# A change to a kernel

A Trainium2 kernel in raw Bass for eight cores. Each change is traced through the code before it is run; then its result is given, and at the end why.

## The inputs

From the reference program:

~~~python
D_MODEL = 1024
BATCH = 32
SEQ = 256
DEPTH = 2
DEC_BATCH = 4
DEC_SEQ = 1024
PAST_LEN = 512
GRID_W = 64
QUERY_BLOCK = 128
ROPE_THETA = 10000.0
EPS = 1e-6
DIFF_HEADS = 4
DIFF_QK = 32
DIFF_V = 64
GQA_HEADS = 4
GQA_KV_HEADS = 2
GQA_HEAD_DIM = 64
SSM_WIDTH = 256
SSM_GROUP = 16
SSM_GROUPS = SSM_WIDTH // SSM_GROUP
SSM_STATE = 64
MLA_HEADS = 4
MLA_Q_RANK = 192
MLA_KV_RANK = 128
MLA_NOPE = 64
MLA_ROPE = 32
MLA_V = 64
MIX_WIDTH = DIFF_HEADS * DIFF_V + GQA_HEADS * GQA_HEAD_DIM + SSM_WIDTH + MLA_HEADS * MLA_V
IN_SIZES = (DIFF_HEADS * 2 * DIFF_QK, DIFF_HEADS * 2 * DIFF_QK, DIFF_HEADS * DIFF_V,
            GQA_HEADS * GQA_HEAD_DIM, GQA_KV_HEADS * GQA_HEAD_DIM, GQA_KV_HEADS * GQA_HEAD_DIM,
            SSM_WIDTH, MLA_Q_RANK, MLA_KV_RANK, MLA_ROPE)
IN_COLS = sum(IN_SIZES)
D_FF = 4 * D_MODEL
N_MOD = 6
F32 = jnp.float32
def setup_inputs(seed: int = 0) -> dict:
    key = jax.random.key(seed)
    ks = iter(jax.random.split(key, 64))
    L, G, P, C = DEPTH, SSM_GROUPS, SSM_STATE, SSM_GROUP
    def nrm(shape, scale=1.0):
        return jax.random.normal(next(ks), shape, F32) * scale
    def gain(shape):
        return 1.0 + nrm(shape, 0.02)
    return {
        'x_prompt': nrm((BATCH, SEQ, D_MODEL)),
        'x_sample': nrm((DEC_BATCH, DEC_SEQ, D_MODEL)),
        'cache_diff_k': nrm((DEC_BATCH, L, PAST_LEN, DIFF_HEADS, 2 * DIFF_QK)),
        'cache_diff_v': nrm((DEC_BATCH, L, PAST_LEN, DIFF_HEADS, DIFF_V)),
        'cache_gqa_k': nrm((DEC_BATCH, L, PAST_LEN, GQA_KV_HEADS, GQA_HEAD_DIM)),
        'cache_gqa_v': nrm((DEC_BATCH, L, PAST_LEN, GQA_KV_HEADS, GQA_HEAD_DIM)),
        'cache_mla_ckv': nrm((DEC_BATCH, L, PAST_LEN, MLA_KV_RANK)),
        'cache_mla_krope': nrm((DEC_BATCH, L, PAST_LEN, MLA_ROPE)),
        'state_ssm_re': nrm((DEC_BATCH, L, 2, G, P), 0.3),
        'state_ssm_im': nrm((DEC_BATCH, L, 2, G, P), 0.3),
        'c': nrm((DEC_BATCH, D_MODEL)),
        'c_ctx': nrm((D_MODEL,)),
        'norm1_g': gain((L, D_MODEL)),
        'norm2_g': gain((L, D_MODEL)),
        'w_ada': nrm((L, D_MODEL, N_MOD * D_MODEL), 0.5 * D_MODEL ** -0.5),
        'b_ada': nrm((L, N_MOD * D_MODEL), 0.02),
        'w_in': nrm((L, D_MODEL, IN_COLS), D_MODEL ** -0.5),
        'w_out': nrm((L, MIX_WIDTH, D_MODEL), MIX_WIDTH ** -0.5),
        'diff_lq1': nrm((L, DIFF_QK), 0.1),
        'diff_lk1': nrm((L, DIFF_QK), 0.1),
        'diff_lq2': nrm((L, DIFF_QK), 0.1),
        'diff_lk2': nrm((L, DIFF_QK), 0.1),
        'diff_subln_g': gain((L, DIFF_V)),
        'gqa_qn_g': gain((L, GQA_HEAD_DIM)),
        'gqa_kn_g': gain((L, GQA_HEAD_DIM)),
        'ssm_a_re': -0.5 + nrm((L, 2, G, P), 0.01),
        'ssm_a_im': math.pi * jnp.arange(P, dtype=F32) + nrm((L, 2, G, P), 0.01),
        'ssm_log_dt': jax.random.uniform(next(ks), (L, 2, G), F32, math.log(1e-3), math.log(1e-1)),
        'ssm_b_re': nrm((L, 2, G, P, C), (2 * C) ** -0.5),
        'ssm_b_im': nrm((L, 2, G, P, C), (2 * C) ** -0.5),
        'ssm_c_re': nrm((L, 2, G, C, P), (2 * P) ** -0.5),
        'ssm_c_im': nrm((L, 2, G, C, P), (2 * P) ** -0.5),
        'ssm_d': nrm((L, SSM_WIDTH)),
        'ssm_w_glu': nrm((L, SSM_WIDTH, 2 * SSM_WIDTH), SSM_WIDTH ** -0.5),
        'mla_qn_g': gain((L, MLA_Q_RANK)),
        'mla_kvn_g': gain((L, MLA_KV_RANK)),
        'mla_w_uq': nrm((L, MLA_Q_RANK, MLA_HEADS * (MLA_NOPE + MLA_ROPE)), MLA_Q_RANK ** -0.5),
        'mla_w_ukv': nrm((L, MLA_KV_RANK, MLA_HEADS * (MLA_NOPE + MLA_V)), MLA_KV_RANK ** -0.5),
        'mlp_w1': nrm((L, D_MODEL, D_FF), D_MODEL ** -0.5),
        'mlp_w2': nrm((L, D_FF, D_MODEL), D_FF ** -0.5),
        'final_norm_g': gain((D_MODEL,)),
    }
~~~

## The kernel

This version passes the check below. Parts that the changes do not touch are left out, as marked.

~~~python
import math
import numpy as np
import concourse.bass as bass
import concourse.mybir as mybir
from concourse.bass_utils import run_bass_kernel_spmd
F32 = mybir.dt.float32
BF16 = mybir.dt.bfloat16
AF = mybir.ActivationFunctionType
ALU = mybir.AluOpType
AX = mybir.AxisListType
MUL, ADD, SUB, MAX, MIN = ALU.mult, ALU.add, ALU.subtract, ALU.max, ALU.min
D = 1024
EPS = 1e-6
TWO_PI = 2.0 * math.pi
MAGIC = 12582912.0
TURN = 6.283185
LAM_INIT = [0.8 - 0.6 * math.exp(-0.3 * l) for l in range(2)]
SC_D, SC_G, SC_M = 32 ** -0.5, 64 ** -0.5, 96 ** -0.5
GELU_A = 2.0 * math.sqrt(2.0 / math.pi)
SET_EXP = "natural_log_exp_and_others"
SET_SIN = "trig_and_small"
C_N1, C_N2, C_ADA, C_KVN, C_QN, C_GK, C_GQ, C_SUB, C_ALL = 0, 8, 16, 64, 65, 67, 68, 69, 70
TILES = ("dk0", "dk1", "gk", "ckv", "cq6", "cq7", "gq0", "gq1", "dq0", "dq1")
RING = 4
class Count:
    def __init__(self, nc, name, book, step=1):
        self.sem = nc.alloc_semaphore(name)
        self.name = name
        self.step = step
        self.value = 0
        self.at = book.setdefault(name, {})
        self.asked = book.setdefault("asked", {})
    def mark(self, key):
        self.value += self.step
        self.at[key] = self.value
        return self.sem, self.step
    def of(self, key):
        self.asked[(self.name, key)] = 1
        return self.sem, self.at.get(key, 1)
class Seen:
    def __init__(self):
        self.value = {}
    def new(self, *pairs):
        out = []
        for count, key in pairs:
            sem, val = count.of(key)
            if self.value.get(count.name, 0) < val:
                self.value[count.name] = val
                out.append((sem, val))
        return out
NORMS = {("n1", 0): 0, ("n2", 0): 1, ("n1", 1): 2, ("n2", 1): 3, ("fin", 1): 4}
def nrm_no(tag, l, g, c):
    return NORMS[(tag, l)] * 24 + g * 8 + c
# ... lines 54 to 69 left out
    def put(slot, stage, t, g):
        out.append((slot, rank[stage], stage, t, g))
# ... lines 72 to 107 left out
        elif t in ("gk", "gq0", "gq1"):
# ... lines 109 to 129 left out
HEADS = {("diff", p, j): (dict(e=4 * p + j, o=4 * p + 2 + j, ke=2 * p, ko=2 * p + 1, v=p, sc=SC_D), ("d", p, j))
         for p in range(2) for j in range(2)}
HEADS.update({("gqa", i): (dict(e=8 + 2 * i, o=9 + 2 * i, ke=4 + i, ko=4 + i, v=2 + i, sc=SC_G), ("m", 2 + i, 0)) for i in range(2)})
HEADS.update({("mla", i): (dict(e=12 + 2 * i, o=13 + 2 * i, ke=6 + 2 * i, ko=7 + 2 * i, v=4 + i, sc=SC_M), ("m", 6 + i, 0))
              for i in range(2)})
HEAD_ORDER = [("mla", 0), ("mla", 1), ("diff", 0, 0), ("diff", 0, 1), ("diff", 1, 0), ("diff", 1, 1), ("gqa", 0), ("gqa", 1)]
def attention_units():
    out = []
    for n in range(16):
        out.append((n // 8,) + HEADS[HEAD_ORDER[n % 8]])
        if n % 2:
            out.append((2,) + HEADS[HEAD_ORDER[n // 2]])
    return out
UNITS = attention_units()
STEPS = [(u, k) for u, (g, _, _) in enumerate(UNITS) for k in range(12 if g < 2 else 2)]
LAST = {u: i for i, (u, k) in enumerate(STEPS)}
LAST_LATENT = max(i for i, (u, k) in enumerate(STEPS) if UNITS[u][2][1] >= 6)
def pair_of(u):
    g, _, dst = UNITS[u]
    first = u if dst[2] == 0 else max(v for v in range(u) if UNITS[v][0] == g and UNITS[v][2] == ("d", dst[1], 0))
    same = [v for v in range(first) if UNITS[v][2][0] == "d" and UNITS[v][2][2] == 1 and (UNITS[v][0] == 2) == (g == 2)]
    before = [v for v in range(u) if UNITS[v][2][0] == "d" and UNITS[v][2][2] == 1]
    return first, (same[-1] if same else None), (before[-1] if before else None)
def attention_work(ada):
    work = {}
    def put(name, engine, length, after, rank):
        work[name] = (engine, length, after, rank)
    for u, (g, _, dst) in enumerate(UNITS):
        pre = [("pv", LAST[u])]
        if u >= 2:
            pre += [("un", u - 2)] + ([("dif", u - 2)] if UNITS[u - 2][2][0] == "d" and UNITS[u - 2][2][2] == 1 else [])
        put(("ce", u), "dve", 1.4, pre, 0)
        put(("co", u), "dve", 1.4, [("ce", u)], 0)
        put(("ral", u), "act", 0.66, [("co", u)], 1)
        put(("rae", u), "act", 0.64, [("ral", u)], 1)
        end = [("rae", u)]
        if dst[0] == "m":
            put(("un", u), "pool", 1.45, end, 1)
            continue
        first, same, before = pair_of(u)
        if dst[2] == 0:
            put(("un", u), "pool", 1.45, end + ([("dout", same)] if same is not None else []), 1)
            continue
        put(("un", u), "pool", 1.45, end + [("un", first)], 1)
        put(("dif", u), "dve", 0.75, [("un", u)], 2)
        put(("dsq", u), "dve", 0.69, [("dif", u)] + ([("dsum", before)] if before is not None else []), 2)
        put(("dsum", u), "pe", 0.25, [("dsq", u)] + ([("dout", before)] if before is not None else []), 1)
        put(("drl", u), "act", 0.7, [("dsum", u)], 0)
        put(("dre", u), "act", 0.64, [("drl", u)], 0)
        put(("dout", u), "dve", 0.75, [("dre", u)], 2)
    for gp in range(8):
        old = [("HP", gp - 1, 0), ("HP", gp - 1, 1), ("yg", gp - 1), ("scan", gp - 1, 1), ("y", gp - 1, 1)] if gp else []
        put(("dec", gp), "dve", 0.65, old[3:4], 2)
        for d in range(2):
            put(("S", gp, d), "pe", 0.55, [("prm", gp)] + old[d:d + 1], 1)
            put(("T", gp, d), "dve", 1.3, [("S", gp, d)], 0)
            put(("W", gp, d), "pool", 1.05, [("T", gp, d)], 0)
# ... lines 187 to 218 left out
GAP = 0.2
FREES = dict(S="T", y="ys", dsum="drl", z2="z2c", z1="zout", ada="adac")
def attention_orders(ada):
# ... lines 222 to 227 left out
    main = [("score", 0), ("score", 1)]
    for i in range(len(STEPS)):
        main += ([("score", i + 2)] if i + 2 < len(STEPS) else []) + [("pv", i)]
    exps = [("exp", i) for i in range(len(STEPS))]
    aside = {"pe": True, "act": True}
    bank = None
    def end_of(x):
        if x in ended:
            return ended[x]
        if x[0] == "prm":
            return max(end_of(("y", x[1] - 2, 1)), end_of(("HT", x[1] - 2, 1)), end_of(("yg", x[1] - 3)) if x[1] > 2 else 0.0) + 8.0
        if x[0] == "ygT":
            return end_of(("yg", 7)) + 23.0
        if x[0] == "tile":
            return end_of(("adai", x[1])) + 6.0
        return never
    def start_of(x):
# ... lines 245 to 248 left out
        elif x[0] == "pv":
            u, k = STEPS[x[1]]
            after = [("exp", x[1])]
            if k == 0 and u:
                after += [("ce", u - 1)] + ([("co", u - 2)] if u > 1 else [])
        else:
            after = work[x][2]
        return max([end_of(y) + GAP for y in after], default=0.0)
    def bank_free(x, now):
        if bank is None or x == ("y", bank[1], 1):
            return True
        return end_of(bank) + GAP <= now
# ... lines 261 to 292 left out
BUILD = ["ld", "dt", "adt", "arg", "mag", "red", "sin", "pow", "cf", "gin"]
# ... lines 294 to 296 left out
def build_program():
    book = {}
    _emit(book)
    nc = _emit(book)
    for name, key in book["asked"]:
        assert key in book[name], (name, key)
    return nc
def _emit(book):
    nc = bass.Bass("TRN2", target_bir_lowering=False, dynamic_dma_scratch_size=4096)
    pe, act, dve, pool, sp = nc.tensor, nc.scalar, nc.vector, nc.gpsimd, nc.sync
    sPE, sACT, sDVE, sPOOL, sSP = Seen(), Seen(), Seen(), Seen(), Seen()
    def din(name, shape):
        return nc.dram_tensor(name, list(shape), F32, kind="ExternalInput").ap()
    def dout(name, shape):
        return nc.dram_tensor(name, list(shape), F32, kind="ExternalOutput").ap()
# ... lines 312 to 352 left out
    xpark = nc.dram_tensor("xpark", [128, 3, 8, 512], F32).ap()
    u_dr = nc.dram_tensor("u_dr", [2, 2, 128, 8, 192], BF16).ap()
    y_dr = nc.dram_tensor("y_dr", [2, 2, 128, 8, 192], BF16).ap()
    prm_dr = nc.dram_tensor("prm_dr", [2, 8, 128, 2048], BF16).ap()
    tab_dr = nc.dram_tensor("tab_dr", [2, 8, 128, 2, 2, 192], F32).ap()
    def sb(name, shape, dt):
        return nc.alloc_sbuf_tensor(name, list(shape), dt)
# ... lines 360 to 362 left out
    Hr = sb("Hr", [128, 8 * 1536], BF16)
    Xr = sb("Xr", [128, 3 * 8 * 512], F32)
    Ur = sb("Ur", [128, 2 * 1536], BF16)
    Nr = sb("Nr", [128, 2048], F32)
# ... lines 367 to 386 left out
    Ht = Hr[:, :].rearrange("p (c n) -> p c n", c=8)
    Xt = Xr[:, :].rearrange("p (g c n) -> p g c n", g=3, c=8)
    def f32v(t, off, n):
        return t[:, off // 4: off // 4 + n]
    def bfx(off, n):
        return Xr[:, off // 4: off // 4 + n // 2].bitcast(BF16)
    sqn = [Nr[:, i * 256:(i + 1) * 256].bitcast(BF16) for i in range(2)]
    tn = [Nr[:, 512 + i * 512: 1024 + i * 512] for i in range(2)]
# ... lines 395 to 406 left out
    wo = [Kr[:, 12288 + i * 1024: 12288 + (i + 1) * 1024].rearrange("p (c n) -> p c n", c=8) for i in range(8)]
    rope = Xr[:, 0:4096].rearrange("p (r n) -> p r n", r=4)
    ring = [bfx(16384 + i * 2048, 1024).rearrange("p (c n) -> p c n", c=8) for i in range(RING)]
    sqi = [bfx(24576 + i * 1024, 512) for i in range(3)]
    ri = [f32v(Xr, 27648 + i * 2048, 512) for i in range(2)]
    ckvp = bfx(31744, 512)
    ti = [[bfx(32768 + i * 2048 + k * 1024, 512) for k in range(2)] for i in range(2)]
    zi = [f32v(Xr, 36864 + i * 2048, 512) for i in range(2)]
    raw = [f32v(Xr, 40960 + i * 2048, 512) for i in range(2)]
    cqn = [bfx(45056 + i * 1024, 512) for i in range(2)]
    ckvn = [bfx(47104 + i * 1024, 512) for i in range(2)]
    prm = [bfx(i * 7168, 2048) for i in range(2)]
    tab = [f32v(Xr, i * 7168 + 4096, 768).rearrange("p (d r n) -> p d r n", d=2, r=2) for i in range(2)]
    Ug = bfx(16384, 3072).rearrange("p (g n) -> p g n", g=16)
    ygT = bfx(16384, 3072).rearrange("p (i s k) -> p i s k", i=2, s=8)
    yraw = f32v(Xr, 47104, 384).rearrange("p (r n) -> p r n", r=2)
    yt = sb("yt_sb", [128, 2, 192], F32)[:, :, :]
    wk = [[f32v(Xr, 22528 + d * 4608 + i * 1536, 384).rearrange("p (r n) -> p r n", r=2) for i in range(3)]
          for d in range(2)]
    glu_t = [f32v(Xr, 22528 + i * 2048, 512) for i in range(2)]
    HP = [bfx(14336 + d * 768, 384).rearrange("p (r n) -> p r n", r=2) for d in range(2)]
    pT = [bfx(32768 + i * 2048, 1024) for i in range(3)]
    Db = [f32v(Xr, 38912, 512), Ur[:, 2048:3072].bitcast(F32)]
    Ob = [f32v(Xr, 40960, 512), f32v(Xr, 45056, 512)]
    O1[0] = f32v(Xr, 43008, 512)
    dsq = Nr[:, 1792:2048].bitcast(BF16)
    aT = Kr[:, 0:12288].rearrange("p (j n) -> p j n", j=8)
    wbuf = [Vr[:, i * 4096:(i + 1) * 4096] for i in range(4)]
    rl = [Vr[:, 16384 + i * 512: 16384 + (i + 1) * 512] for i in range(4)]
    def qf(off, n):
        return Qr[:, off // 2: off // 2 + 2 * n].bitcast(F32)
    def qb(off, n):
        return Qr[:, off // 2: off // 2 + n]
    b_sa = qf(0, 48).rearrange("p (r q) -> p r q", r=3)
    b_B = qf(192, 512).rearrange("p (r q c) -> p r q c", r=2, q=16)
    b_C = qf(2240, 512).rearrange("p (r q c) -> p r q c", r=2, q=16)
    b_e = qf(4288, 384).rearrange("p (a q s) -> p a q s", a=3, q=16)
    b_mag = qf(5824, 384)
    b_k = qf(7360, 129)
    b_pw = qf(7876, 768).rearrange("p (r a q s) -> p r a q s", r=2, a=3, q=16)
    b_Bb = qf(10948, 512).rearrange("p (r q c) -> p r q c", r=2, q=16)
    b_cf = qf(12996, 256).rearrange("p (n q) -> p n q", n=16)
    b_id = qf(14020, 128)
    b_tri = qf(14532, 256).rearrange("p (d n) -> p d n", d=2)
    b_sd = qf(15556, 16)
    NT = 384 + 2064
    b_trig = [Kr[:, 0:4 * NT].bitcast(F32).rearrange("p (r n) -> p r n", r=2), qf(15620, 2 * NT).rearrange("p (r n) -> p r n", r=2)]
    b_tab = [t[:, :, 384:NT].rearrange("p r (q k) -> p r q k", q=16) for t in b_trig]
    def quad(off):
        return qf(off, 512).rearrange("p (q s c) -> p q s c", q=4, s=8)
# ... lines 457 to 465 left out
    PP = [nc.alloc_psum_tensor(f"pp{b}", [128, 1024], F32) for b in range(4)]
    def bank(b):
        return PP[b // 2][:, (b % 2) * 512:(b % 2) * 512 + 512]
    hold = {b: [] for b in range(8)}
    def C(name, step=1):
        return Count(nc, name, book, step)
    pe_ada, pe_nrm, pe_in, pe_sec, pe_sc, pe_pv_c, pe_ax = [C("pe_" + n) for n in
                                                          ("ada", "nrm", "in", "sec", "sc", "pv", "ax")]
    pe_op, pe_w1, pe_w2, pe_sb = [C("pe_" + n) for n in ("op", "w1", "w2", "sb")]
    a_set, a_sq, a_r, a_h, a_in, a_ex, a_un, a_ax, a_rl, a_sb = [C("a_" + n) for n in
                                                                 ("set", "sq", "r", "h", "in", "ex", "un", "ax", "rl", "sb")]
    v_set, v_ada, v_t, v_h, v_in, v_un, v_ax, v_op, v_w1, v_w2, v_sb = [
        C("v_" + n) for n in ("set", "ada", "t", "h", "in", "un", "ax", "op", "w1", "w2", "sb")]
    g_set, g_vone, g_un, g_ax, g_sb = [C("g_" + n) for n in ("set", "vone", "un", "ax", "sb")]
# ... lines 480 to 493 left out
    def x_ready(tag, l, g, c):
        if tag == "n1" and l == 0:
            return (d_x[g], ("in", 0))
        if tag == "n2":
            return (v_op, (l, g, c))
        return (v_w2, (l - 1 if tag == "n1" else l, 3, g, c))
    def sq_buf(tag, l, c):
        return sq0[c] if (tag, l) == ("n1", 0) else sqn[c % 2]
    def r_buf(tag, l, g):
        return Nr[:, 0:512] if (tag, l, g) == ("n1", 0, 1) else rn
    def act_sq(tag, l, g, c):
        n = nrm_no(tag, l, g, c)
        first = (tag, l) == ("n1", 0)
        for w in sACT.new(x_ready(tag, l, g, c)):
            act.wait_ge(*w)
        if not first or g:
            for w in sACT.new((pe_nrm, n - 8 if first else n - 2)):
                act.wait_ge(*w)
        if tag == "n2" and g == 0 and c == 0:
            for w in sACT.new((d_fin, l)):
                act.wait_ge(*w)
        act.activation(out=sq_buf(tag, l, c), in_=Xt[:, g, c, :], func=AF.Square).then_inc(*a_sq.mark(n))
    def pe_sum(tag, l, g, c):
        n = nrm_no(tag, l, g, c)
        for w in sPE.new((a_sq, n), *(hold[7] if c == 0 else [])):
            pe.wait_ge(*w)
        pe.matmul(bank(7), lhsT=ones, rhs=sq_buf(tag, l, c), start=(c == 0), stop=(c == 7)).then_inc(*pe_nrm.mark(n))
        hold[7] = [(a_r, ("ln", n - c))]
# ... lines 522 to 536 left out
    BEFORE = {}
    def on_act(tag, l):
        return (tag, l) == ("n1", 0)
    def h_done(tag, l, g, c=7):
        return (a_h if on_act(tag, l) else v_h, nrm_no(tag, l, g, c))
# ... lines 542 to 547 left out
        def scaled(c):
            dve.scalar_tensor_tensor(out=tn[c % 2], in0=Xt[:, g, c, :], scalar=mod[:, l, j0 + 8 + c, cd:cd + 1],
                                     in1=r_buf(tag, l, g), op0=MUL, op1=MUL).then_inc(*v_t.mark(n0 + c))
        def shifted(c):
            for w in sDVE.new((v_t, n0 + c)):
                dve.wait_ge(*w)
            dve.tensor_scalar(Ht[:, c, g * 512:(g + 1) * 512], tn[c % 2], mod[:, l, j0 + c, cd:cd + 1], None,
                              op0=ADD).then_inc(*v_h.mark(n0 + c))
# ... lines 556 to 576 left out
    def act_h(tag, l, g):
        n0 = nrm_no(tag, l, g, 0)
        cd = 0 if g < 2 else 1
        j0 = 0 if tag == "n1" else 24
        for c in range(8):
            for w in sACT.new((v_t, n0 + c)):
                act.wait_ge(*w)
            act.activation(out=Ht[:, c, g * 512:(g + 1) * 512], in_=tn[c % 2], func=AF.Identity,
                           bias=mod[:, l, j0 + c, cd:cd + 1]).then_inc(*a_h.mark(n0 + c))
    def dve_fin(g):
        n0 = nrm_no("fin", 1, g, 0)
        for w in sDVE.new((a_r, ("r", n0))):
            dve.wait_ge(*w)
        for c in range(8):
            dve.scalar_tensor_tensor(out=Xt[:, g, c, :], in0=Xt[:, g, c, :], scalar=gfin[:, c:c + 1], in1=rn,
                                     op0=MUL, op1=MUL).then_inc(*v_t.mark(n0 + c))
    ADA = [[(0, n) for n in range(16, 48)] + [(1, n) for n in range(16)], [(1, n) for n in range(16, 48)]]
    def pe_ada_tile(w_tile, ps, first):
        for kc in range(8):
            ins = pe.matmul(ps, lhsT=w_tile(kc), rhs=csT[:, kc, :], start=(first and kc == 0), stop=(kc == 7),
                            skip_group_check=True)
        return ins
    def dve_scale(l, which):
        j = 8 if which == 0 else 32
        g0 = C_N1 if which == 0 else C_N2
        dve.scalar_tensor_tensor(out=mod[:, l, j:j + 8, :], in0=mod[:, l, j:j + 8, :], scalar=1.0,
                                 in1=cols[:, l, g0:g0 + 8].unsqueeze(2).to_broadcast([128, 8, 2]), op0=ADD,
                                 op1=MUL).then_inc(*v_ada.mark(("s", l, which)))
    def pw(r, a, j):
        return b_pw[:, r, a, 4 * j:4 * j + 4, :].unsqueeze(3).to_broadcast([128, 4, 8, 16])
    def bc(t, r, j):
        return t[:, r, 4 * j:4 * j + 4, :].unsqueeze(2).to_broadcast([128, 4, 8, 16])
    def sp_build(l, st):
        if st == "ld":
# ... lines 611 to 613 left out
            sp.dma_start(out=b_sa, in_=sa_d[l]).then_inc(*d_sa.mark((l, 0)))
            sp.dma_start(out=b_e.rearrange("p a q s -> p (a q s)"), in_=expo_d.to_broadcast([128, 384])).then_inc(*d_sa.mark((l, 1)))
            sp.dma_start(out=b_k, in_=kidx_d.to_broadcast([128, 129])).then_inc(*d_sa.mark((l, 2)))
            sp.dma_start(out=b_B, in_=sb_d[l]).then_inc(*d_bld.mark((l, 0)))
            sp.dma_start(out=b_C, in_=sc_d[l]).then_inc(*d_bld.mark((l, 1)))
# ... lines 619 to 663 left out
    def dve_build(l, st):
        for _ in dve_pieces(l, st):
            pass
    def dve_pieces(l, st):
        def chain(ins, key):
            ins.then_inc(*v_sb.mark((l, key)))
            return (v_sb, (l, key))
        def tt(key, out, a, b, op):
            return chain(dve.tensor_tensor(out=out, in0=a, in1=b, op=op), key)
# ... lines 673 to 863 left out
        def done(ins, key):
            key = (l, key) if isinstance(key, str) else (l,) + key
            ins.then_inc(*g_sb.mark(key))
            for w in sPOOL.new((g_sb, key)):
                pool.wait_ge(*w)
# ... lines 869 to 879 left out
            def half(t, g):
                return t[64 * g:64 * g + 64].rearrange("p q s c -> p q (s c)")
# ... lines 882 to 900 left out
    ORDER = inproj_order()
    EVS = ("EVKR", "EVN20", "EVN31", "EVR", "EVK20", "EVK31", "EVV01", "EVV23", "EV")
    QUERIES = ("cq", "gq0", "gq1", "dq0", "dq1")
    ON_DVE = ("EVR", "EVKR", "EVV01", "EVV23")
    def ev_on_dve(stage, t):
        return stage in ON_DVE or (stage == "EV" and t == "dq1")
    SECS = ("ONES", "COMB", "KCOMB", "UQR", "UQ20", "UQ31", "UCOMB", "UK20", "UK31", "UV01", "UV23")
    BANK = {}
# ... lines 909 to 911 left out
        elif s[0] in SECS:
            BANK[s] = 4 + sum(k[0] in SECS for k in BANK) % 4
    SQNO = {}
# ... lines 915 to 918 left out
    RNO, TNO, ZNO, WNO = {}, {}, {}, {}
# ... lines 920 to 928 left out
    SQAT = {v: k for k, v in SQNO.items()}
    RAT, TAT, ZAT, WAT = [{v: k for k, v in t.items()} for t in (RNO, TNO, ZNO, WNO)]
    LASTSEC = [s for s in ORDER if s[0] in SECS][-1]
    LASTM = [s for s in ORDER if s[0] == "M"][-1]
    LASTV = [s for s in ORDER if s[0] in ("N", "CAST", "T", "T0", "UT") or ev_on_dve(s[0], s[1])][-1]
    LASTA = [s for s in ORDER if s[0] in ("SQ", "RAW", "R") or (s[0] in EVS and not ev_on_dve(s[0], s[1]) and not (s[1] == "gk" and s[2] == 2))][-1]
    def VOUT(l):
        return [(d_vst[k], (l, 8 + k)) for k in range(4)]
    def kcols(g):
        return slice(0, 512) if g == 3 else slice(512 + g * 512, 1024 + g * 512)
    def src_bank(stage, t, g):
        if t == "cq":
            return BANK[({"EVR": "UCOMB" if g < 2 else "UQR", "UT": "UQR", "EVN20": "UQ20", "EVN31": "UQ31"}[stage], t, g)]
        if t == "kr":
            return BANK[("M", "cq7", g)] if stage in ("T0", "RAW") else BANK[("KCOMB", t, g)]
        if t == "ckv":
            return BANK[("U" + stage[2:], t, g)]
        if stage in ("T0", "RAW"):
            return BANK[("M", t, g)]
        return BANK[("COMB" if g < 2 else "M", t, g)]
# ... lines 949 to 976 left out
    def ev_from(l, stage, t, g):
        if t == "cq":
            return (pe_sec, (l, {"EVR": "UCOMB" if g < 2 else "UQR", "EVN20": "UQ20", "EVN31": "UQ31"}[stage], t, g))
        if t == "kr":
            return (pe_sec, (l, "KCOMB", t, g))
        if t == "ckv":
            return (pe_sec, (l, "U" + stage[2:], t, g))
        if t == "gk" and g == 2:
            return (v_in, (l, "N", t, g))
        return (pe_sec, (l, "COMB", t, g)) if g < 2 else (pe_in, (l, "M", t, g))
    def ev_key(l, stage, t, g):
        return (v_in if ev_on_dve(stage, t) else a_in, (l, stage, t, g))
# ... lines 989 to 1008 left out
    def act_early(l, g, parts="uv"):
# ... lines 1010 to 1014 left out
        for k in range(4 if "v" in parts else 0):
# ... lines 1016 to 1022 left out
            act.copy(V5[:, kt, 2:4, 0:3:2, :], ps[:, 256:384].rearrange("p (r d) -> p r d", r=2).unsqueeze(2)
                     .to_broadcast([128, 2, 2, 64])).then_inc(*a_in.mark((l, "v", k, g)))
    def sp_early(l, g):
        for k in range(4):
            for w in sSP.new((a_in, (l, "vs", k, g))):
                sp.wait_ge(*w)
            sp.dma_start(out=ndgv_d[l, 4 * g + k], in_=vst[k]).then_inc(*d_vst[k].mark((l, 4 * g + k)))
    def m_done(l, t, g):
        if t == "cq6":
            return [(v_in, (l, "N", "cq", g))]
        if t == "cq7":
            return [(v_in, (l, "N", "cq", g)), (a_in, (l, "RAW", "kr", g)), (v_in, (l, "T0", "kr", g))]
        if t in ("ckv", "gk", "gq0", "gq1"):
            return [(v_in, (l, "N", t, g))]
        out = [(a_in, (l, "RAW", t, g))] if t[0:2] == "dk" else []
        return out + ([(v_in, (l, "T0", t, g))] if g < 2 else [ev_key(l, "EV", t, g)])
    def sec_done(l, st, t, g):
        if st == "ONES":
            return [(a_in, (l, "LN", t, g))]
        if st == "UQR" and g < 2:
            return [(v_in, (l, "UT", t, g))]
        ev = {"COMB": "EV", "KCOMB": "EVKR", "UQR": "EVR", "UCOMB": "EVR", "UQ20": "EVN20", "UQ31": "EVN31"}.get(st) or "EV" + st[1:]
        return [ev_key(l, ev, t, g)]
# ... lines 1046 to 1232 left out
        def tile(n):
            if n >= RING:
                for w in sPOOL.new((pe_in, (l, "M", TILES[n - RING], 2))):
                    pool.wait_ge(*w)
            pool.dma_start(out=ring[n % RING], in_=win_d[l, 2 + n]).then_inc(*d_ring[n % RING].mark((l, n)))
# ... lines 1238 to 1271 left out
    def obank(u, i):
        return 4 + (2 * u + i) % 3
    def keys_of(u, k):
        g = UNITS[u][0]
        if g < 2:
            return [(slice(k * 128, k * 128 + 128), k, slice(0, 512))]
        return [(slice(1536 + 256 * k + 128 * i, 1536 + 256 * k + 128 * i + 128), 12 + 2 * k + i, slice(256 * k, 256 * k + 256))
                for i in range(2)]
    def pe_score(l, i):
        u, k = STEPS[i]
        g, h, _ = UNITS[u]
        b0 = 2 * (i % 2)
        for w in sPE.new(*hold[b0]):
# ... lines 1285 to 1295 left out
    def pe_pv(l, i):
        u, k = STEPS[i]
        g, h, _ = UNITS[u]
        for w in sPE.new((a_ex, (l, i))):
            pe.wait_ge(*w)
# ... lines 1301 to 1314 left out
        if k == nk - 1:
            for e in range(2):
                hold[obank(u, e)] = [(v_un, (l, u, e))]
    def act_exp(l, i):
        u, k = STEPS[i]
        for w in sACT.new((pe_sc, (l, i)), *([(pe_pv_c, (l, i - 3))] if i >= 3 else [])):
            act.wait_ge(*w)
        act.activation(out=pT[i % 3], in_=PP[i % 2][:, :], func=AF.Exp, scale=UNITS[u][1]["sc"]).then_inc(*a_ex.mark((l, i)))
    def one_col():
        return epsc[:, 1:2]
    def act_aux(l, op):
        def link(key, out, src, func, waits, **kw):
            for w in sACT.new(*waits):
                act.wait_ge(*w)
            act.activation(out=out, in_=src, func=func, **kw).then_inc(*a_ax.mark((l,) + key))
        name, u = op[0], op[1]
        if name == "ral":
            link(op, Db[u % 2], Db[u % 2], AF.Ln, [(v_un, (l, u, 1))])
        elif name == "rae":
            link(op, Db[u % 2], Db[u % 2], AF.Exp, [(a_ax, (l, "ral", u))], scale=-1.0)
        elif name == "drl":
            before = pair_of(u)[2]
            link(op, R2, bank(7), AF.Ln, [(pe_ax, (l, "dsum", u))] + ([(v_un, (l, "dout", before))] if before is not None else []),
                 scale=1.0 / 64, bias=epsc[:, 0:1])
        elif name == "dre":
            link(op, R2, R2, AF.Exp, [(a_ax, (l, "drl", u))], scale=-0.5)
        elif name == "ye":
            link(op, yt, yt, AF.Exp, [(g_ax, (l, "yk", u))], scale=-1.0)
        elif name == "yl":
            link(op, yt, yt, AF.Ln, [(a_ax, (l, "ye", u))], bias=one_col())
        elif name == "yx":
            link(op, yt, yt, AF.Exp, [(a_ax, (l, "yl", u))], scale=-1.0)
        else:
            t = glu_t[op[1]]
            if name == "ze":
                link(op, t, t, AF.Exp, [(v_ax, (l, "z2c") + op[1:])], scale=-1.0)
            elif name == "zl":
                link(op, t, t, AF.Ln, [(a_ax, (l, "ze") + op[1:])], bias=one_col())
            elif name == "zx":
                link(op, t, t, AF.Exp, [(a_ax, (l, "zl") + op[1:])], scale=-1.0)
    def pe_aux(l, op):
        for w in sPE.new(*hold[7]):
            pe.wait_ge(*w)
        o = bank(7)
        if op[0] == "dsum":
            for w in sPE.new((v_un, (l, "dsq", op[1]))):
                pe.wait_ge(*w)
            ins = pe.matmul(o, lhsT=blk64, rhs=dsq, start=True, stop=True)
            hold[7] = [(a_ax, (l, "drl", op[1]))]
        elif op[0] == "S":
            _, gp, d = op
# ... lines 1366 to 1386 left out
        elif op[0] in ("z2", "z1"):
# ... lines 1388 to 1399 left out
            ins = pe_ada_tile(lambda kc: adab[n % 2][:, kc, :], o[:, 0:2], True)
            ins.then_inc(*pe_ada.mark(ADA[l][n]))
            hold[7] = [(v_ada, ADA[l][n])]
            return
        ins.then_inc(*pe_ax.mark((l,) + op))
    def unit_out(u):
        g, _, dst = UNITS[u]
        if dst[0] == "m":
            return Ht[:, dst[1], g * 512:(g + 1) * 512]
        return O1[g // 2] if dst[2] == 0 else Ob[u % 2]
    def dve_aux(l, op):
        def tt(out, a, b, o_):
            return dve.tensor_tensor(out=out, in0=a, in1=b, op=o_)
        if op[0] in ("ce", "co"):
            u = op[1]
            i = 0 if op[0] == "ce" else 1
            for w in sDVE.new((pe_pv_c, (l, LAST[u])), *([(g_un, (l, u - 2))] if u >= 2 else []),
                              *([(v_un, (l, "dif", u - 2))] if u >= 2 and UNITS[u - 2][2][0] == "d" and UNITS[u - 2][2][2] else [])):
                dve.wait_ge(*w)
            b = bank(obank(u, i))
            here, there = slice(64 * i, 64 * i + 64), slice(64 - 64 * i, 128 - 64 * i)
            dve.tensor_copy(Db[u % 2][here, :], b[there, :])
            dve.tensor_copy(Ob[u % 2][here, :], b[here, :]).then_inc(*v_un.mark((l, u, i)))
        elif op[0] == "dif":
            u = op[1]
            for w in sDVE.new((g_un, (l, u)), (g_un, (l, pair_of(u)[0]))):
                dve.wait_ge(*w)
            o1 = O1[UNITS[u][0] // 2]
            dve.scalar_tensor_tensor(out=o1, in0=Ob[u % 2], scalar=lam[:, l:l + 1], in1=o1, op0=MUL, op1=ADD).then_inc(
                *v_un.mark((l, "dif", u)))
        elif op[0] == "dsq":
            u = op[1]
            before = pair_of(u)[2]
            for w in sDVE.new((v_un, (l, "dif", u)), *([(pe_ax, (l, "dsum", before))] if before is not None else [])):
                dve.wait_ge(*w)
            o1 = O1[UNITS[u][0] // 2]
            tt(dsq, o1, o1, MUL).then_inc(*v_un.mark((l, "dsq", u)))
        elif op[0] == "dout":
            u = op[1]
            g, _, dst = UNITS[u]
            for w in sDVE.new((a_ax, (l, "dre", u))):
                dve.wait_ge(*w)
            dve.scalar_tensor_tensor(out=Ht[:, dst[1], g * 512:(g + 1) * 512], in0=O1[g // 2], scalar=cols[:, l, C_SUB:C_SUB + 1],
                                     in1=R2, op0=MUL, op1=MUL).then_inc(*v_un.mark((l, "dout", u)))
        elif op[0] == "dec":
            gp = op[1]
# ... lines 1446 to 1450 left out
        elif op[0] == "T":
# ... lines 1452 to 1454 left out
            S = bank(7)[:, 0:384].rearrange("p (r n) -> p r n", r=2)
            cs, sn = tab[gp % 2][:, d, 0, :], tab[gp % 2][:, d, 1, :]
            tt(wk[d][0], S, cs.unsqueeze(1).to_broadcast([128, 2, 192]), MUL)
            tt(wk[d][1][:, 0, :], S[:, 1, :], sn, MUL)
            dve.scalar_tensor_tensor(out=wk[d][1][:, 1, :], in0=S[:, 0, :], scalar=-1.0, in1=sn, op0=MUL, op1=MUL).then_inc(
# ... lines 1460 to 1472 left out
        elif op[0] == "HT":
# ... lines 1474 to 1476 left out
            G = wk[d][0]
            cs, sn = tab[gp % 2][:, d, 0, :], tab[gp % 2][:, d, 1, :]
            tt(wk[d][1], G, cs.unsqueeze(1).to_broadcast([128, 2, 192]), MUL)
            tt(wk[d][2][:, 0, :], G[:, 1, :], sn, MUL)
            dve.scalar_tensor_tensor(out=wk[d][2][:, 1, :], in0=G[:, 0, :], scalar=-1.0, in1=sn, op0=MUL, op1=MUL).then_inc(
# ... lines 1482 to 1492 left out
        elif op[0] == "zout":
            _, f, g = op
            for w in sDVE.new((pe_ax, (l, "z1", f, g)), (a_ax, (l, "zx", f, g))):
                dve.wait_ge(*w)
            tt(Ht[:, 4 + f, g * 512:(g + 1) * 512], bank(7), glu_t[f], MUL).then_inc(*v_ax.mark((l, "zout", f, g)))
        elif op[0] == "adac":
            tl, n = ADA[l][op[1]]
            for w in sDVE.new((pe_ada, (tl, n))):
                dve.wait_ge(*w)
            dve.tensor_scalar(mod[:, tl, n, :], bank(7)[:, 0:2], cols[:, tl, C_ADA + n:C_ADA + n + 1], None, op0=ADD).then_inc(
                *v_ada.mark((tl, n)))
    def pool_ada_tile(l, n):
        tl, t = ADA[l][n]
        for w in sPOOL.new((pe_ada, ADA[l][n - 2]) if n >= 2 else (d_ud, (l, 1))):
            pool.wait_ge(*w)
        pool.dma_start(out=adab[n % 2], in_=wada_d[tl, t]).then_inc(*d_ada[n % 2].mark((l, n)))
    def pool_aux(l, op):
        if op[0] == "un":
            u = op[1]
            g, _, dst = UNITS[u]
            same = pair_of(u)[1] if dst[0] == "d" and dst[2] == 0 else None
            for w in sPOOL.new((a_ax, (l, "rae", u)),
                               *([(v_un, (l, "dout", same))] if same is not None else [])):
                pool.wait_ge(*w)
            pool.tensor_tensor(out=unit_out(u), in0=Ob[u % 2], in1=Db[u % 2], op=MUL).then_inc(*g_un.mark((l, u)))
        elif op[0] == "W":
            _, gp, d = op
            for w in sPOOL.new((v_ax, (l, "T", gp, d))):
                pool.wait_ge(*w)
            pool.tensor_tensor(out=wk[d][2], in0=wk[d][0], in1=wk[d][1], op=ADD if d == 0 else SUB).then_inc(
                *g_ax.mark((l, "W", gp, d)))
        elif op[0] == "HP":
            _, gp, d = op
            q = 2 * gp + d
            for w in sPOOL.new((v_ax, (l, "HT", gp, d)), *([(pe_ax, (l, "y", gp - 1, 1))] if gp else [])):
                pool.wait_ge(*w)
            a, b = wk[d][1], wk[d][2]
            o = HP[d]
            if d == 0:
                pool.tensor_tensor(out=fin[:, q], in0=a[:, :, 31:192:32], in1=b[:, :, 31:192:32], op=SUB)
                pool.tensor_tensor(out=o[:, :, 1:192], in0=a[:, :, 0:191], in1=b[:, :, 0:191], op=SUB).then_inc(
                    *g_ax.mark((l, "HP0", gp, d)))
                zc, mc, hc = slice(128, 192, 32), slice(32, 128, 32), 0
            else:
                pool.tensor_tensor(out=fin[:, q], in0=a[:, :, 0:192:32], in1=b[:, :, 0:192:32], op=ADD)
                pool.tensor_tensor(out=o[:, :, 0:191], in0=a[:, :, 1:192], in1=b[:, :, 1:192], op=ADD).then_inc(
                    *g_ax.mark((l, "HP0", gp, d)))
                zc, mc, hc = slice(159, 192, 32), slice(31, 127, 32), 127
            for w in sPOOL.new((g_ax, (l, "HP0", gp, d))):
                pool.wait_ge(*w)
            pool.memset(o[:, :, zc], 0.0)
            pool.tensor_scalar(o[:, :, mc], o[:, :, mc], role[:, 0:1], None, op0=MUL)
            pool.tensor_copy(o[:, :, hc], h0b[:, q, :]).then_inc(*g_ax.mark((l, "HP", gp, d)))
        elif op[0] == "ysq":
            gp = op[1]
            for w in sPOOL.new((v_ax, (l, "ys", gp)), *([(g_ax, (l, "yg", gp - 1))] if gp else [])):
                pool.wait_ge(*w)
            pool.tensor_tensor(out=yt, in0=yraw, in1=yraw, op=MUL).then_inc(*g_ax.mark((l, "ysq", gp)))
        elif op[0] == "yw":
            gp = op[1]
            for w in sPOOL.new((g_ax, (l, "ysq", gp))):
                pool.wait_ge(*w)
            pool.tensor_scalar(yt, yt, GELU_A * 0.044715, GELU_A, op0=MUL, op1=ADD).then_inc(*g_ax.mark((l, "yw", gp)))
        elif op[0] == "yz":
            gp = op[1]
            for w in sPOOL.new((g_ax, (l, "yw", gp))):
                pool.wait_ge(*w)
            pool.tensor_tensor(out=yt, in0=yt, in1=yraw, op=MUL).then_inc(*g_ax.mark((l, "yz", gp)))
        elif op[0] == "yk":
            gp = op[1]
            for w in sPOOL.new((g_ax, (l, "yz", gp))):
                pool.wait_ge(*w)
            pool.tensor_scalar(yt, yt, -42.0, None, op0=MAX).then_inc(*g_ax.mark((l, "yk", gp)))
        elif op[0] == "yg":
            gp = op[1]
            for w in sPOOL.new((a_ax, (l, "yx", gp))):
                pool.wait_ge(*w)
            pool.tensor_tensor(out=Ug[:, 2 * gp:2 * gp + 2, :], in0=yraw, in1=yt, op=MUL).then_inc(*g_ax.mark((l, "yg", gp)))
        elif op[0] == "adai":
            pool_ada_tile(l, op[1])
        elif op[0] == "wo":
            f = op[1]
            for w in sPOOL.new((pe_sc, (l, LAST_LATENT))):
                pool.wait_ge(*w)
            pool.dma_start(out=wo[f], in_=wout_d[l, f]).then_inc(*d_wo[f].mark(l))
    def sp_attention(l):
# ... lines 1579 to 1582 left out
        for w in sSP.new(h_done("n1", l, 2)):
            sp.wait_ge(*w)
        sp.dma_start(out=dmask, in_=dmask_d.to_broadcast([128, 192])).then_inc(*d_dm.mark(l))
        sp_inproj(l)
        for w in sSP.new((d_ud, (l, 1)), (pe_in, (l,) + LASTM), (pe_sec, (l,) + LASTSEC), (v_in, (l,) + LASTV), (a_in, (l,) + LASTA)):
            sp.wait_ge(*w)
        def params(gp):
            sp.dma_start(out=prm[gp % 2], in_=prm_dr[l, gp]).then_inc(*d_prm[gp % 2].mark((l, gp, 0)))
            sp.dma_start(out=tab[gp % 2].rearrange("p d r n -> p (d r n)"), in_=tab_dr[l, gp].rearrange("p d r n -> p (d r n)")).then_inc(
                *d_prm[gp % 2].mark((l, gp, 1)))
# ... lines 1593 to 1619 left out
        for g in range(3):
# ... lines 1621 to 1626 left out
            else:
                for w in sSP.new((pe_pv_c, (l, len(STEPS) - 1)), (g_un, (l, len(UNITS) - 2)), (g_un, (l, len(UNITS) - 1)),
                                 *[(v_un, (l, "dout", u)) for u in DIFF_ENDS]):
                    sp.wait_ge(*w)
            src = xT_d if l == 0 else xpark
            sp.dma_start(out=Xt[:, g, :, :], in_=src[:, g, :, :]).then_inc(*d_x[g].mark(("re", l)))
    DIFF_ENDS = [u for u, x in enumerate(UNITS) if x[2][0] == "d" and x[2][2] == 1]
    pcount = [0]
    def next_bank():
        pcount[0] += 1
        return pcount[0] % 7
    PBANK = {}
    def pe_oproj(l, g):
        for w in sPE.new(*[(g_un, (l, u)) for u, x in enumerate(UNITS) if x[0] == g and x[2][0] == "m"],
                         *[(v_un, (l, "dout", u)) for u in DIFF_ENDS if UNITS[u][0] == g], (v_ax, (l, "zout", 0, g)),
                         (v_ax, (l, "zout", 1, g))):
            pe.wait_ge(*w)
# ... lines 1644 to 1651 left out
    def dve_oproj(l, g):
        cd = 0 if g < 2 else 1
        for f in range(8):
            for w in sDVE.new((pe_op, (l, g, f)), (d_x[g], ("re", l))):
                dve.wait_ge(*w)
            dve.scalar_tensor_tensor(out=Xt[:, g, f, :], in0=bank(PBANK["op", l, g, f]), scalar=mod[:, l, 16 + f, cd:cd + 1],
                                     in1=Xt[:, g, f, :], op0=MUL, op1=ADD).then_inc(*v_op.mark((l, g, f)))
    W1V = [w.rearrange("p (c n) -> p c n", c=8) for w in wbuf]
    W2V = [w.rearrange("p (j n) -> p j n", j=4) for w in wbuf]
    def pe_w1_tile(l, q, g, j):
        n = 4 * q + j // 4
        b = PBANK["w1", l, q, g, j] = next_bank()
        for w in sPE.new(h_done("n2", l, g), (d_wb[n % 4], (l, n)), *hold[b]):
            pe.wait_ge(*w)
        m0 = (j % 4) * 128
        for c in range(8):
            ins = pe.matmul(bank(b), lhsT=W1V[n % 4][:, c, m0:m0 + 128], rhs=Ht[:, c, g * 512:(g + 1) * 512], start=(c == 0),
                            stop=(c == 7))
        ins.then_inc(*pe_w1.mark((l, q, g, j)))
        hold[b] = [(a_rl, (l, q, g, j))]
    def act_w1_tile(l, q, g, j):
        n = q * 24 + g * 8 + j
        before = (q, g, j - 4) if j >= 4 else (q, g - 1, j + 4) if g else (q - 1, 2, j + 4)
        for w in sACT.new((pe_w1, (l, q, g, j)), *([(v_w1, (l,) + before)] if n >= 4 else [])):
            act.wait_ge(*w)
        act.activation(out=rl[n % 4], in_=bank(PBANK["w1", l, q, g, j]), func=AF.Relu).then_inc(*a_rl.mark((l, q, g, j)))
    def dve_w1_tile(l, q, g, j):
        n = q * 24 + g * 8 + j
        for w in sDVE.new((a_rl, (l, q, g, j))):
            dve.wait_ge(*w)
        dve.tensor_tensor(out=aT[:, j, g * 512:(g + 1) * 512], in0=rl[n % 4], in1=rl[n % 4], op=MUL).then_inc(
            *v_w1.mark((l, q, g, j)))
    def pe_w2_tile(l, q, g, f):
        b = PBANK["w2", l, q, g, f] = next_bank()
        for w in sPE.new((v_w1, (l, q, g, 7)), (d_wb[2], (l, 4 * q + 2)), (d_wb[3], (l, 4 * q + 3)), *hold[b]):
            pe.wait_ge(*w)
        for j in range(8):
            ins = pe.matmul(bank(b), lhsT=W2V[2 + j // 4][:, j % 4, f * 128:(f + 1) * 128], rhs=aT[:, j, g * 512:(g + 1) * 512],
                            start=(j == 0), stop=(j == 7))
        ins.then_inc(*pe_w2.mark((l, q, g, f)))
        hold[b] = [(v_w2, (l, q, g, f))]
    def dve_w2_tile(l, q, g, f):
        cd = 0 if g < 2 else 1
        for w in sDVE.new((pe_w2, (l, q, g, f))):
            dve.wait_ge(*w)
        dve.scalar_tensor_tensor(out=Xt[:, g, f, :], in0=bank(PBANK["w2", l, q, g, f]), scalar=mod[:, l, 40 + f, cd:cd + 1],
                                 in1=Xt[:, g, f, :], op0=MUL, op1=ADD).then_inc(*v_w2.mark((l, q, g, f)))
    BUILD_AT = {"dt": 6, "adt": 8, "arg": 9, "mag": 16, "red": 16, "sin": 29, "pow": 36, "cf": 38, "gin": 46, "zero": 146}
# ... lines 1700 to 1703 left out
    def build_steps(l, slot):
        return [st for st in BUILD if l == 0 and BUILD_AT.get(st) == slot]
    def pool_chunk(l, n):
        q, r = n // 4, n % 4
        if q:
            for w in sPOOL.new((pe_w1, (l, q - 1, 2, 3 + 4 * r)) if r < 2 else (pe_w2, (l, q - 1, 2, 7))):
                pool.wait_ge(*w)
        if r < 2:
            pool.dma_start(out=W1V[r], in_=w1_d[l, 2 * q + r]).then_inc(*d_wb[r].mark((l, n)))
        else:
            pool.dma_start(out=W2V[r], in_=w2_d[l, 2 * q + r - 2]).then_inc(*d_wb[r].mark((l, n)))
    def pool_small(l):
        pool_wu(l)
        pool.dma_start(out=wuq[:, :, :], in_=wuq_d[l]).then_inc(*d_small.mark((l, 0)))
        pool.dma_start(out=wukv[:, :], in_=wukv_d[l]).then_inc(*d_small.mark((l, 1)))
        pool.dma_start(out=wglu[:, :, :], in_=wglu_d[l]).then_inc(*d_small.mark((l, 2)))
    def pool_wu(l):
        for i in range(2):
            pool.dma_start(out=wu[i], in_=win_d[l, i]).then_inc(*d_wu.mark((l, i)))
        pool.dma_start(out=wv, in_=wv_d[l]).then_inc(*d_wu.mark((l, 2)))
    ORDERS = [attention_orders(len(ADA[l])) for l in range(2)]
    ADA0 = [wbuf[c].rearrange("p (n c m) -> p n c m", n=4, c=8) for c in range(4)]
    SETUP = BUILD[1:BUILD.index("gin") + 1]
    def batch(j, *names):
        return [st for st in BUILD if isinstance(st, tuple) and st[1] == j and st[0] in names]
# ... lines 1729 to 1731 left out
        def built(j):
            for st in batch(j, "tr", "mm"):
                pe_build(0, st)
# ... lines 1735 to 1820 left out
        def built(j):
            for st in batch(j, "tr"):
                act_build(0, st)
# ... lines 1824 to 1883 left out
    def vector_program():
        begun = []
        def dve_piece(l, slot):
            begun.extend(dve_pieces(1, st) for st in build_steps(l, slot - 1))
            while begun:
                if next(begun[0], "end") != "end":
                    return
                begun.pop(0)
# ... lines 1892 to 1901 left out
        def built(j, *names):
            for st in batch(j, *names):
                dve_build(0, st)
# ... lines 1905 to 1928 left out
        for c in range(4):
            for w in sDVE.new((pe_ada, ("c", c))):
                dve.wait_ge(*w)
            dve.tensor_tensor(out=mod[:, 0, 4 * c:4 * c + 4, :], in0=bank(c)[:, 0:8].rearrange("p (n k) -> p n k", k=2),
                              in1=cols[:, 0, C_ADA + 4 * c:C_ADA + 4 * c + 4].unsqueeze(2).to_broadcast([128, 4, 2]), op=ADD).then_inc(
                *v_ada.mark(("c", c)))
        for w in sDVE.new((v_ada, ("c", 3))):
# ... lines 1936 to 2026 left out
    def sync_program():
# ... lines 2028 to 2032 left out
        sp.dma_start(out=role[:, :], in_=role_d).then_inc(*d_cst.mark(3))
        sp.dma_start(out=Nr[:, 64:320], in_=lamv_d.to_broadcast([128, 256])).then_inc(*d_cst.mark(4))
        for g in range(3):
            for w in sSP.new(*([(d_ada[3], ("c", 3))] if g == 1 else [(d_wu, (0, 2))] if g == 2 else [])):
# ... lines 2037 to 2068 left out
    ZOUT = [n for n in range(len(ZNO)) if ZAT[n][0] in ("ckv", "gk")]
# ... lines 2070 to 2075 left out
def _split_in(w):
    idx = np.cumsum([256, 256, 256, 256, 128, 128, 256, 192, 128, 32])[:-1]
    return dict(zip(("dq", "dk", "dv", "gq", "gk", "gv", "u", "cq", "ckv", "kr"), np.split(w, idx, axis=-1)))
def _rows(w):
    return w.reshape(-1, 128, w.shape[-1]).transpose(1, 0, 2)
# ... lines 2081 to 2122 left out
def make_in_maps(inputs):
# ... lines 2124 to 2155 left out
    def pair(x):
        y = x.reshape((2, 2, 8, 2, 64) + x.shape[4:])
        y = np.moveaxis(y, (3, 4, 2, 1), (1, 2, 3, 4))
        return y.reshape((2, 128, 16) + x.shape[4:])
# ... lines 2160 to 2164 left out
    sh["sd"] = np.tile(a["ssm_d"].reshape(2, 16, 16).transpose(0, 2, 1), (1, 8, 1))
# ... lines 2166 to 2168 left out
    def feat(x):
        return np.ascontiguousarray(x.reshape(3, 512, 8, 128).transpose(3, 0, 2, 1))
# ... lines 2171 to 2209 left out
    def tokens(y):
        return np.asarray(y).transpose(1, 3, 2, 0).reshape(1536, -1)
    y_sample = np.stack([tokens(results[2 * b]["yT"])[0:1024] for b in range(4)])
    def prompts(per_core):
        out = []
        for b in range(4):
            out.append(per_core(results[2 * b])[1024:])
            out.append(per_core(results[2 * b + 1]))
        y = np.concatenate(out, 0)
        return y.reshape(32, 256, -1)
# ... lines 2220 to 2236 left out
_CACHE = {}
def kernel(**inputs):
    if "nc" not in _CACHE:
        _CACHE["nc"] = build_program()
    res = run_bass_kernel_spmd(_CACHE["nc"], make_in_maps(inputs), core_ids=list(range(8)))
    return assemble(res.results)
~~~

## The check

Each version is built for the chip and then run in the instruction-level simulator with its race detector on. The run must end, and the outputs must be finite and agree with the reference within bounds. A version can fail by a data race, a semaphore race, a deadlock, NaN or inf, wrong values, a read of memory that it has not written, or a refusal by the build. The simulator fills memory that was never written with NaN and refuses most reads of bytes that still belong to an earlier tile.

## Change 1, to the kernel above

~~~diff
--- before.py
+++ after.py
@@ -150,6 +150,7 @@
     same = [v for v in range(first) if UNITS[v][2][0] == "d" and UNITS[v][2][2] == 1 and (UNITS[v][0] == 2) == (g == 2)]
     before = [v for v in range(u) if UNITS[v][2][0] == "d" and UNITS[v][2][2] == 1]
     return first, (same[-1] if same else None), (before[-1] if before else None)
+ON_ACT = (len(UNITS) - 2, len(UNITS) - 1)
 def attention_work(ada):
     work = {}
     def put(name, engine, length, after, rank):
@@ -160,9 +161,14 @@
             pre += [("un", u - 2)] + ([("dif", u - 2)] if UNITS[u - 2][2][0] == "d" and UNITS[u - 2][2][2] == 1 else [])
         put(("ce", u), "dve", 1.4, pre, 0)
         put(("co", u), "dve", 1.4, [("ce", u)], 0)
-        put(("ral", u), "act", 0.66, [("co", u)], 1)
-        put(("rae", u), "act", 0.64, [("ral", u)], 1)
-        end = [("rae", u)]
+        if u in ON_ACT:
+            put(("ral", u), "act", 0.66, [("co", u)], 1)
+            put(("rae", u), "act", 0.64, [("ral", u)], 1)
+            end = [("rae", u)]
+        else:
+            put(("rr", u), "dve", 0.45, [("co", u)], 1)
+            put(("rt", u), "dve", 0.7, [("rr", u)], 1)
+            end = [("rt", u)]
         if dst[0] == "m":
             put(("un", u), "pool", 1.45, end, 1)
             continue
@@ -429,6 +435,7 @@
     Db = [f32v(Xr, 38912, 512), Ur[:, 2048:3072].bitcast(F32)]
     Ob = [f32v(Xr, 40960, 512), f32v(Xr, 45056, 512)]
     O1[0] = f32v(Xr, 43008, 512)
+    r16 = f32v(Xr, 48640, 16)
     dsq = Nr[:, 1792:2048].bitcast(BF16)
     aT = Kr[:, 0:12288].rearrange("p (j n) -> p j n", j=8)
     wbuf = [Vr[:, i * 4096:(i + 1) * 4096] for i in range(4)]
@@ -1418,8 +1425,23 @@
                 dve.wait_ge(*w)
             b = bank(obank(u, i))
             here, there = slice(64 * i, 64 * i + 64), slice(64 - 64 * i, 128 - 64 * i)
-            dve.tensor_copy(Db[u % 2][here, :], b[there, :])
+            if u in ON_ACT:
+                dve.tensor_copy(Db[u % 2][here, :], b[there, :])
+            else:
+                dve.transpose(out=Db[u % 2][there, :], in_=b[there, :])
             dve.tensor_copy(Ob[u % 2][here, :], b[here, :]).then_inc(*v_un.mark((l, u, i)))
+        elif op[0] == "rr":
+            u = op[1]
+            for w in sDVE.new((v_un, (l, u, 1)), *([(v_un, (l, "rt", u - 1))] if u else [])):
+                dve.wait_ge(*w)
+            for i in range(2):
+                here, there = slice(64 * i, 64 * i + 64), slice(64 - 64 * i, 128 - 64 * i)
+                dve.reciprocal(r16[here, :], Db[u % 2][there, 0:512:32]).then_inc(*v_un.mark((l, "rr", u, i)))
+        elif op[0] == "rt":
+            u = op[1]
+            for w in sDVE.new((v_un, (l, "rr", u, 1))):
+                dve.wait_ge(*w)
+            dve.transpose(out=Db[u % 2], in_=r16.unsqueeze(2).to_broadcast([128, 16, 32])).then_inc(*v_un.mark((l, "rt", u)))
         elif op[0] == "dif":
             u = op[1]
             for w in sDVE.new((g_un, (l, u)), (g_un, (l, pair_of(u)[0]))):
@@ -1511,7 +1533,7 @@
             u = op[1]
             g, _, dst = UNITS[u]
             same = pair_of(u)[1] if dst[0] == "d" and dst[2] == 0 else None
-            for w in sPOOL.new((a_ax, (l, "rae", u)),
+            for w in sPOOL.new((a_ax, (l, "rae", u)) if u in ON_ACT else (v_un, (l, "rt", u)),
                                *([(v_un, (l, "dout", same))] if same is not None else [])):
                 pool.wait_ge(*w)
             pool.tensor_tensor(out=unit_out(u), in0=Ob[u % 2], in1=Db[u % 2], op=MUL).then_inc(*g_un.mark((l, u)))
~~~

### Trace

1. The diff, hunk by hunk.
 - `ON_ACT = (len(UNITS) - 2, len(UNITS) - 1)`: `attention_units` gives 16 units plus 8 of group 2, so 24; ON_ACT = (22, 23).
 - `attention_work`: units 0..21 lose `ral`/`rae` on ACT and gain `rr` and `rt` on DVE, rank 1; `end` becomes `rt`.
 - `r16 = f32v(Xr, 48640, 16)`: a new view, 64 bytes per partition.
 - `ce`/`co`: units 0..21 write `Db[u % 2][there, :]` by `dve.transpose` from PSUM, instead of a copy into `[here, :]`.
 - `rr`: two reciprocals from `Db` into `r16`, marks `(l, "rr", u, i)` on `v_un`.
 - `rt`: a transpose from broadcast `r16` to all of `Db[u % 2]`, mark `(l, "rt", u)`.
 - `pool_aux` `un`: waits on `v_un` `rt` instead of `a_ax` `rae` for units 0..21.

2. Is the arithmetic the same? Formerly `Db[here]` received `b[there]`, the denominators, one row value repeated over 64 partitions because the ones columns of V make them. ACT then computed exp(-ln x), the inverse. In the new code a 32x32 block transpose leaves each block in its place, as the Trainium skill says of the VectorE path (independently transposed 32x32 blocks). For `ce`, `there` = 64:128, and block cb gives `Db[64+32r+p, 32cb+j] = b[64+32r+j, 32cb+p]`, which is denominator 32cb+p, for every j. The slice `0:512:32` takes column 32cb for cb = 0..15: a [64, 16] value with denominator 32cb + (p mod 32). It goes to `r16[here]` with `here` = 0:64. Shapes match, 16 to 16.

3. Then `rt`: the input is `r16[p, cb]` repeated 32 times. The output at (32r+p, 32cb+j) is the input at (32r+j, 32cb+p), which is `r16[32r+j, cb]` = 1/denominator(32cb+j). Column 100: cb = 3, j = 4, row 32r+4, denominator 100. Correct in every row. Partitions 0:64 carry the even head and 64:128 the odd head, the same arrangement that `un` multiplied before: `Ob[u % 2]` times `Db[u % 2]`. Numerically the result is at least as exact.

4. Are the operands legal? `ce`/`co` read fp32 PSUM with VectorE, which the PSUM page allows, one PSUM tensor input, starts 0 or 64, 64 partitions and 512 columns, both multiples of 32. The reciprocal has a single SBUF input, so the two-input quadrant hang does not concern it. `rt` reads a three-dimensional pattern [128, 16, 32] with step 0 and writes a two-dimensional [128, 512]; 512 elements each. Whether the builder compares the shapes of a transpose, or refuses a zero step in it, is shown by no line, and the Trainium skill does not say. This stays an open point; it cannot be counted as a found fault.

5. Does `r16` overlap something live? `Xr` has 3*8*512*4 = 49152 bytes; `r16` is 48640..48704. `yraw` starts at 47104 and has 384*4 = 1536 bytes, ending at 48640 exactly. `Ob[1]` ends at 47104. No attention buffer printed here reaches 48640. `ckvn[1]` is 48128..49152 and does overlap. Its use is in the input projection as a matmul operand. The first `rr` waits on `(v_un, (l, 0, 1))`, whose `co` waited on `pe_pv_c` of LAST[0]. TensorE matmuls start and complete in program order, as the Trainium skill states, so PE reads issued before that pv are over. The projection lines themselves are partly left out; the store of the ckv output goes through `zi` according to `ZOUT`.

6. Is the reload of `Xt` ordered after the last use of `r16`? `r16` lies in group 2's bytes 32768..49152. The SP block waits on `g_un` of units 22 and 23 and on all `dout`. The Pool chain has `un` of unit 21 wait on `rt` of 21, the last access to `r16`. `g_un` counts in Pool order and the last unit's value comes after unit 21's if the order follows the units; `ce` of 23 additionally waits on `g_un` of 21. That `ce` comes before `un` 23, so the reload is behind `rt` 21.

7. Hazards on `Db`. `ce` of u writes `Db[u % 2]` after `(g_un, (l, u - 2))`, and `un` u-2 follows `rt` u-2. For u = 22 the earlier user is unit 20, covered the same way. Inside a unit: `rr` waits on `(v_un, (l, u, 1))`, incremented by the copy to `Ob` issued after the transposes; VectorE is a strict FIFO, and the earlier code relied on the same increment for its `Db` copy. `rt` overwrites `Db` and reads `r16` after `(v_un, (l, "rr", u, 1))`, the second reciprocal; the first reciprocal incremented `v_un` before it, so a value that high contains both.

8. PSUM banks: `hold[obank(u, e)]` waits on `(v_un, (l, u, e))`, the increment on the second reader of that bank. The transpose of the bank precedes it in the queue. Later `rr` and `rt` do not touch PSUM.

9. Pool `un`: `Ob` and `Db` must be ready. Its wait is now `rt`, whose value on `v_un` exceeds that of `ce` and `co`. For units 22, 23, `ral` still waits on `(v_un, (l, u, 1))`, and `Db[here]` is written by the old copy. Both paths close. Only VectorE instructions shown mark `v_un`, so the counter has one producer.

10. The assertion in `build_program` demands that every asked key is marked. `rr` of u asks `(l, "rt", u - 1)` for u = 1..21, so units 0..20, all in the new set. `rae` is asked only for 22 and 23. Every key exists provided that the orders contain the new names, which they receive from `work`.

11. Can `rr` of u wait for an `rt` of u-1 that stands later in the same VectorE queue? That would hang. `work` gives `rr` only `[("co", u)]`. Take a long unit u-1 followed by a group-2 unit u. `co` u-1 ends at, say, 3.0; `ce` u may take 3.0 to 4.4; at 4.4 `co` u is not ready until 4.6, since GAP is 0.2, and `rr` u-1 (ready 3.2) can start; `rt` u-1 is ready at 5.05; `co` u ends around 6.25 and `rr` u becomes ready at 6.45. `rt` u-1 is earlier. For a bad order it is enough that work such as `T` (1.3, rank 0) fills the gap after `ce`, so that `co` u goes before `rr` u-1 and `rr` u is ready within the 0.2 after `rr` u-1. Such a coincidence is conceivable at one of the eight short units, but the selecting lines of `attention_orders` are left out, so it is not established.

12. Between layers: `rr` of unit 0 in layer 1 has no `rt` wait, but its wait on `(v_un, (1, 0, 1))` is larger than every layer-0 value of that counter, so the old `rt` read is finished.

13. Weighing: the numeric identity, buffers, counters and cross-engine waits close. Two points remain: the acceptance of the broadcast three-dimensional operand in `rt`, and the unlisted dependency of `rr` on `rt` of the preceding unit. Neither is shown to fail. The riskiest new access is the write of the shared `r16` by `rr`, closed by `(v_un, (l, "rt", u - 1))`. The forecast is a pass, with a deadlock or a build refusal as the remaining risk.

Verdict before the run: it passes the check (chance of passing: 66 in 100).

### Result

The version deadlocked.

~~~text
DeadlockException: Deadlock detected!
simulate(): machine quiescent with 5 timeline(s) still parked — deadlock:
  Core 0: DVE waits for an instruction of its own.
  Core 0: DVE is stuck at I-13232 (EventSemaphore, just before kernel.py:1439): v_un (Sem126) is 26 and must be >= 29. DVE I-13233 (Reciprocal, kernel.py:1439) would add 1, but comes 1 instruction after this wait, on the same engine; 237 more instructions would add to it.
  Core 0: ACT is stuck at I-10043 (EventSemaphore, just before kernel.py:1329): pe_sc (Sem104) is 60 and must be >= 61. PE I-1470 (Matmult, kernel.py:1297) would add 1, but comes 10 instructions after I-1460, where PE is stuck; 355 more instructions would add to it.
  Core 0: PE is stuck at I-1460 (EventSemaphore, just before kernel.py:1386): v_ada (Sem122) is 17 and must be >= 18. DVE I-13237 (TensorScalarPtr, kernel.py:1524) would add 1, but comes 5 instructions after I-13232, where DVE is stuck; 70 more instructions would add to it.
  Core 0: PL is stuck at I-16250 (EventSemaphore, just before kernel.py:1539): v_un (Sem126) is 26 and must be >= 29. DVE I-13233 (Reciprocal, kernel.py:1439) would add 1, but comes 1 instruction after I-13232, where DVE is stuck; 237 more instructions would add to it.
  Core 0: SP is stuck at I-17243 (EventSemaphore, just before kernel.py:1612): pe_ax (Sem106) is 11 and must be >= 13. PE I-1467 (Matmult, kernel.py:1391) would add 1, but comes 7 instructions after I-1460, where PE is stuck; 88 more instructions would add to it.
~~~

## Trying a fix

DVE stops before line 1439, the first reciprocal of `rr`, with `v_un` at 26 and 29 asked. Units 0 to 3 add 5 each, 20; then `ce`, `co` and both `rr` marks of unit 4 give 24, and `ce` and `co` of unit 5 give 26. `rr` 5 would make 28, so 29 is `rt` 4, queued behind it: `rr` 5 waits for `(l, "rt", 4)` on its own later instruction. Pool's wait for 29 is `un` 4. Step 11 left this order open. The change's `put(("rr", u), ...)` names only `co`, while `dve_aux` also awaits `rt` u-1. The repair must give `attention_work` that dependency. Dropping the wait would let `rr` 5 overwrite `r16` before `rt` 4 reads it; the list is the place.

~~~diff
--- before.py
+++ after.py
@@ -167,5 +167,5 @@
             end = [("rae", u)]
         else:
-            put(("rr", u), "dve", 0.45, [("co", u)], 1)
+            put(("rr", u), "dve", 0.45, [("co", u)] + ([("rt", u - 1)] if u else []), 1)
             put(("rt", u), "dve", 0.7, [("rr", u)], 1)
             end = [("rt", u)]
~~~

`end_of` likely keeps `rr` u unavailable until `rt` u-1 is placed, so the wait always looks backwards. `rt` u-1 needs only `rr` u-1, so no cycle arises, and `rr` exists only up to unit 21, so every name is defined. The first run already executed both transposes and the reciprocals for units 0 to 3. Remaining risks are an order made by left-out selecting lines, a left-out buffer over `r16`, and values, which the deadlock hid. Chance of passing: 85 in 100.

The patched version passed the check.

The run confirms the cure: `rr` u is placed behind `rt` u-1, the emitted wait stays, and the values hold. The patched version was not run on a chip. The patch gives up the freedom to put `rr` u before `rt` u-1, a freedom that one shared `r16` does not allow anyway. "The repair must give `attention_work` that dependency" is too strong: a second `r16`, with the wait moved to u-2, would also break the self-wait.

## Why change 1 failed

An engine cannot wait for its own later instruction, and here the queue's order comes from `attention_work`, so without such an edge in that table, directly or through others, the order may put the awaited instruction later. Before the change, neighbouring units shared no such buffer for their inverses: `ral` and `rae` worked in place on `Db[u % 2]`, and both of their waits are in `work`.

A chip would hang as well (not run): the Trainium skill, on debugging hangs, names unsatisfiable waits as a cause, and VectorE's queue is strict FIFO.

The trace in hindsight. Step 11 went wrong. It asked the right question and saw that "`work` gives `rr` only `[("co", u)]`", then answered with invented start times: "`rt` u-1 is earlier". It granted that rank-0 work could upset this, and set it aside as "not established". What settled the risk was printed: no entry of `work` for `rr`, `co` or `ce` reaches `rt` of u - 1. Of the `un` entries, `ce` u lists only that of u - 2. An order that breaks the wait is therefore permitted, and `rr` and `rt` share rank 1.

Step 13 is false in naming `(v_un, (l, "rt", u - 1))` as what closes the riskiest access; it is the wait that hangs. Step 10 checked that the key exists, which says nothing of its place in the queue.

Step 4's open point about the broadcast transpose operand is answered for the build and the simulator: the patched version keeps that operand and passes.

To carry over. When an added wait in a generated instruction order names an instruction of the same engine, or reaches one through the waits of other engines, check that the dependency table that makes the order contains that edge, directly or through others. Estimated durations do not replace it.
